# Differential attention layer followed by a retention layer, for two sequences

A Trainium2 kernel in Tile, and a series of changes to it. Each change is traced through the code, then its result is given.

The kernel records every instruction with `plan.op`, giving the keys it reads and writes, and `arrange` later picks the order in which the instructions are emitted. A `Buf` is one turn in a ring of `bufs` places; its first write waits for all users of the turn that held the place before it. Token tiles are normalised, nearly all in place, transposed on PE into PSUM banks, split into high and low float32r halves, and multiplied by weights in seven products per unit, each in three passes. Both layers walk heads and the two sequences `g`, with scores, weighting and output projection planned a few tiles apart, and `todo` holding postponed output steps. Loads and stores go through `dma`, whose `lands` value is only the planner's estimate of when the data arrives.

## The inputs

The reference program's inputs, by name, type and shape:

~~~text
x_prompt: float32 [1, 512, 1024]
x_sample: float32 [1, 512, 1024]
norm_g: float32 [2, 1024]
da_w_in: float32 [1, 1024, 8192]
da_lambda_q1: float32 [1, 128]
da_lambda_k1: float32 [1, 128]
da_lambda_q2: float32 [1, 128]
da_lambda_k2: float32 [1, 128]
da_subln_g: float32 [1, 256]
da_w_out: float32 [1, 2048, 1024]
ret_w_in: float32 [1, 1024, 6144]
ret_decay_fwd: float32 [1, 8]
ret_decay_bwd: float32 [1, 8]
ret_subln_g: float32 [1, 256]
ret_w_out: float32 [1, 2048, 1024]
final_norm_g: float32 [1024]
~~~

## The kernel

This version passes the check below. Parts that the changes do not touch are left out, as marked.

~~~python
import itertools
import math
from contextlib import ExitStack
import concourse.bass as bass
import concourse.tile as tile
from concourse import mybir
from concourse._compat import with_exitstack
F32 = mybir.dt.float32
F32R = mybir.dt.float32r
AF = mybir.ActivationFunctionType
ALU = mybir.AluOpType
AX = mybir.AxisListType
P = 128
S = 512
D = 1024
KT = D // P
NT = S // P
NH = 8
NG = 2
DI = 2048
SC = P ** -0.5
EPS = 1e-6
SUB_EPS = 1e-5
LAMBDA_INIT = 0.8 - 0.6 * math.exp(-0.3 * 0)
GUARD = (256 * SUB_EPS) ** -0.5
MAN = [mybir.EngineType.PE, mybir.EngineType.DVE, mybir.EngineType.Activation, mybir.EngineType.Pool,
       mybir.EngineType.SP]
ENGINES = ("PE", "ACT", "DVE", "POOL", "SP")
PASSES = ((0, 0), (0, 1), (1, 0))
WS_BUFS = 7
LAG = 4
B_OF = dict(P1="B11", P2="B21", P5="T1", P6="T2", P3="B22", P7="T3", P4="T4")
B_SLOT = dict(B11=0, B21=4, T1=8, T2=12, B22=16, T3=20, T4=24)
BANK_OF = dict(P1="x", P6="x", P7="x", P4="x", P5="z", P3="z", P2="y")
OPENS = ("P1", "P5", "P2")
BANKS = ("pj", "sc", "o", "tp")
SEQ = ("P1", "P2", "P5", "P6", "P3", "P7", "P4")
class Buf:
    def __init__(self, plan, tag, bufs, make):
        self.tag, self.make, self.tile = tag, make, None
        self.ring = plan.rings.setdefault(tag, [])
        self.nth = len(self.ring)
        self.ring.append(self)
        self.bufs = bufs
        self.users, self.first = [], None
        self.also = None
    @property
    def t(self):
        if self.tile is None:
            self.tile = self.make(self.nth % self.bufs)
        return self.tile
    def __getitem__(self, at):
        return self.t[at]
class Plan:
    WINDOW = 24
    AFTER = dict(PE=0.2, DVE=0.12, ACT=0.13, POOL=0.13, SP=0.0)
    SAME = dict(PE=0.0, DVE=0.11, ACT=0.11, POOL=0.0, SP=0.0)
    BUS = 380.0
    AHEAD = 15.0
    def __init__(self):
        self.rings, self.state, self.ops = {}, {}, []
        self.first = None
        self.lands = 2.0
    def op(self, eng, cost, fn, r=(), w=(), lands=0.0, kb=0, load=False, wait=0.0):
        n = len(self.ops)
        costs = eng if isinstance(eng, dict) else {eng: cost}
        preds, order = set(), set()
        for keys, writes in ((r, False), (w, True)):
            keys = [key if isinstance(key, tuple) else (key, None) for key in keys]
            keys += [(k.also, part) for k, part in keys if isinstance(k, Buf) and k.also]
            for thing, part in keys:
                parts = self.state.setdefault(id(thing), {"thing": thing})
                if isinstance(thing, Buf):
                    if thing.nth + thing.bufs < len(thing.ring):
                        late = thing.ring[thing.nth + thing.bufs]
                        assert late.first is None, f"{thing.tag} {thing.nth} is used after its place was taken"
                    if thing.first is None:
                        assert writes, f"{thing.tag} is read before it is written"
                        thing.first = n
                        if thing.nth:
                            before = thing.ring[thing.nth - 1].first
                            assert before is not None, f"{thing.tag}: places are taken out of turn"
                            order.add(before)
                        if thing.nth >= thing.bufs:
                            preds.update(thing.ring[thing.nth - thing.bufs].users)
                    elif thing.first != n:
                        order.add(thing.first)
                    if thing.tag in BANKS:
                        preds.update(u for u in thing.users if u != n and not (
                            len(costs) == 1 and costs.keys() == self.ops[u][0].keys()))
                    thing.users.append(n)
                for q, entry in parts.items():
                    if q == "thing" or not (part is None or q is None or q == part):
                        continue
                    if entry[0] is not None:
                        preds.add(entry[0])
                    if writes:
                        preds.update(entry[1])
                if writes:
                    if part is None:
                        for q in [q for q in parts if q != "thing"]:
                            del parts[q]
                    parts[part] = [n, []]
                else:
                    parts.setdefault(part, [None, []])[1].append(n)
        preds.discard(n)
        order.discard(n)
        if load and self.first is not None:
            order.add(self.first)
        order -= preds
        self.ops.append((costs, fn, sorted(preds), sorted(order), lands, kb, load, wait))
        return n
    def arrange(self, starts):
# ... lines 114 to 145 left out
        def known(n):
            for e in ops[n][0]:
                heapq.heappush(soon[e], (ready[n] + ops[n][7], n))
# ... lines 149 to 230 left out
):
# ... lines 232 to 235 left out
    cp = ctx.enter_context(tc.tile_pool(name="cp", bufs=1))
    ar = ctx.enter_context(tc.tile_pool(name="ar", bufs=1))
    wk = ctx.enter_context(tc.tile_pool(name="wk", bufs=1))
    pj = ctx.enter_context(tc.tile_pool(name="pj", bufs=1, space=bass.MemoryType.PSUM))
    sc = ctx.enter_context(tc.tile_pool(name="sc", bufs=1, space=bass.MemoryType.PSUM))
    dr = ctx.enter_context(tc.tile_pool(name="dr", bufs=1, space=bass.MemoryType.DRAM))
    SIZE = dict(raw=1024, st=1024, c=512, e=512, m=512, os=1024)
    places = {}
    cnt = [0]
    def view(pool, tag, i, size, shape, dt=F32):
        n = math.prod(shape[1:])
        if (tag, i) not in places:
# ... lines 248 to 251 left out
            else:
                places[tag, i] = pool.tile([P, size], F32, tag=f"{tag}{i}", name=f"{tag}_{i}", bufs=1)
# ... lines 254 to 261 left out
    def work(tag, shape, bufs, dt=F32, name=None):
        size = SIZE.get(tag, shape[1])
        return Buf(plan, tag, bufs, lambda i: view(wk, tag, i, size, shape, dt))
    PAD = 64
    gaps = [0] * (WS_BUFS - 1)
    arena = ar.tile([P, 18 * 1024 + 128], F32R, tag="arena", name="arena")
    rings, pads = [], []
    for i in range(WS_BUFS):
        rings.append(ar.tile([P, 1024 + 32], F32R, tag=f"ws{i}", name=f"ws_{i}"))
        if i < WS_BUFS - 1:
            pads.append(ar.tile([P, PAD - 32], F32, tag=f"pad{i}", name=f"pad_{i}"))
    def slot(n, shape, dt=F32R, shift=0):
        size = math.prod(shape[1:])
        at = None if n in (12, 13) or n >= 20 else n if n < 12 else n - 2
        if at is None:
            assert not shift
            cnt[0] += 1
            label = f"b_{cnt[0]}"
            return Buf(plan, f"b{n}", 1, lambda i: cp.tile(shape, dt, tag=f"b{n}", name=label))
        assert dt == F32R
        lo = at * 1024 + shift
        def make(i):
            t = arena[:, lo:lo + size]
            return t.rearrange("p (a b) -> p a b", a=shape[1]) if len(shape) == 3 else t
        b = Buf(plan, f"b{n}", 1, make)
        b.also = Buf(plan, f"edge{at + 1 if shift else at}", 1, None)
        return b
    def const(shape, tag, dt=F32, size=None):
        return Buf(plan, tag, 1, lambda i: view(cp, tag, i, size or math.prod(shape[1:]), shape, dt))
    def ws_t(shape, wide=False):
        def make(i):
            lo = 28 if wide else 0
            t = rings[i][:, lo:lo + 1024]
            if len(shape) == 3:
                return t.rearrange("p (a b) -> p a b", a=shape[1])
            return t.rearrange("p (a b c) -> p a b c", a=shape[1], b=shape[2])
        return Buf(plan, "ws", WS_BUFS, make)
    def raw_t(shape):
        return work("raw", shape, 4)
    def st_t(shape, name="st"):
        return work("st", shape, 3, name=name)
    def c_t(name="c"):
        return work("c", [P, S], 4, name=name)
    def e_t(name="e"):
        return work("e", [P, S], 8, name=name)
    def m_t(name="m"):
        return work("m", [P, S], 4, name=name)
    def os_t(dt=F32R, name="os"):
        return work("os", [P, 2, S], 3, dt, name)
    def col(n=1, tag="col", bufs=4):
        return work(tag, [P, n], bufs)
    BUFS = dict(pj=3, sc=2, o=2, tp=1)
    def bank(tag, name=None):
        return Buf(plan, tag, BUFS[tag], lambda i: view(pj if tag == "pj" else sc, tag, i, S, [P, S]))
    def dram(shape, name):
        return dr.tile(shape, F32, tag=name, name=name)
    def run(gen):
        for _ in gen:
            pass
    def step(gen, n=1):
        for _ in range(n):
            next(gen, None)
    def act(n, fn, r, w):
        plan.op("ACT", 0.1 + 0.00083 * n, fn, r, w)
    def dve(n, fn, r, w, wait=0.0):
        plan.op("DVE", 0.07 + 0.00104 * n, fn, r, w, wait=wait)
    def axpy(n, fn, r, w):
        plan.op("DVE", 0.13 + 0.00104 * n, fn, r, w)
    def pool(n, fn, r, w):
        plan.op("POOL", 0.15 + 0.0024 * n, fn, r, w)
    def evac(n, out, src, scale, r, w, each=0.00115):
        def fn(e):
            if e == "ACT":
                nc.scalar.activation(out(), src(), AF.Copy, scale=scale())
            else:
                nc.vector.tensor_scalar(out(), src(), scale(), None, op0=ALU.mult)
        plan.op(dict(DVE=0.07 + each * n, ACT=0.1 + 0.00092 * n), 0, fn, r, w)
    def pe(cost, fn, r, w, wait=0.0):
        plan.op("PE", cost, fn, r, w, wait=wait)
    def dma(out, in_, r, w, kb, eng=None, lands=None):
        lands = plan.lands if lands is None else lands
        q = eng or nc.sync
        plan.op("SP" if eng is None else "ACT", 0.62, lambda: q.dma_start(out(), in_()), r, w, lands=lands + kb / 200.0,
                kb=kb, load=any(isinstance(k[0] if isinstance(k, tuple) else k, Buf) for k in w))
    def hi_of(n, dst, src, r, w):
        act(n, lambda: nc.scalar.copy(dst(), src()), r, w)
    def lo_of(n, dst, src, hi, r, w):
        dve(n, lambda: nc.vector.tensor_tensor(dst(), src(), hi().bitcast(F32), op=ALU.subtract), r, w)
    ident = const([P, P], "ident")
    dma(lambda: ident.t, lambda: ident_in, [], [ident], 64, nc.scalar)
    plan.first = len(plan.ops) - 1
    mhalf = const([P, NT], "mhalf")
    dve(4, lambda: nc.vector.memset(mhalf.t, -0.5), [], [mhalf])
    rows = work("m", [P, P], 4, name="rows")
    gcol = const([P, 28], "gcol")
    dve(1, lambda: nc.vector.memset(gcol[:, 20:21], D * EPS), [], [(gcol, 4)])
    for i, (lo, hi, src) in enumerate((
            (0, 16, norm_g.rearrange("l (k p) -> (l k) p", p=P)),
            (16, 18, da_subln_g.rearrange("l (k p) -> (l k) p", p=P)),
            (18, 20, ret_subln_g.rearrange("l (k p) -> (l k) p", p=P)))):
        dma(lambda lo=lo, hi=hi: rows[lo:hi, :], lambda src=src: src, [], [(rows, i)], 8, nc.scalar)
    plan.first = None
    def gains(behind):
        gps = bank("pj", "gps")
        pe(0.1, lambda: nc.tensor.transpose(gps[:, 0:20], rows[0:20, :], ident[0:20, 0:20]),
           [rows, ident, behind], [gps])
        dve(8, lambda: nc.vector.tensor_copy(gcol[:, 0:8], gps[:, 0:8]), [gps], [(gcol, 0)])
        dve(8, lambda: nc.vector.tensor_scalar(gcol[:, 8:16], gps[:, 8:16], math.sqrt(D), None, op0=ALU.mult),
            [gps], [(gcol, 3)])
        dve(2, lambda: nc.vector.tensor_scalar(
            gcol[:, 16:18], gps[:, 16:18], 8.0 * (1.0 - LAMBDA_INIT) * GUARD, None, op0=ALU.mult), [gps], [(gcol, 1)])
        dve(2, lambda: nc.vector.tensor_scalar(gcol[:, 18:20], gps[:, 18:20], 8.0, None, op0=ALU.mult),
            [gps], [(gcol, 2)])
    def gain(layer, k):
        return gcol[:, layer * KT + k:layer * KT + k + 1]
    def load_tab(tab):
        c, s = const([P, S], "cos"), const([P, S], "sin")
        dma(lambda: c.t, lambda: tab[0], [], [c], 256)
        dma(lambda: s.t, lambda: tab[1], [], [s], 256)
        return c, s
    Bop = {}
    powers = const([P, NH, NT], "powers")
    def make_b(layer, source):
        def parts(name, k, hi, lo, r):
            t = slot(B_SLOT[name] + k, [P, 2, S])
            hi(lambda: t[:, 0, :], r, [(t, 0)])
            lo(lambda: t[:, 1, :], lambda: t[:, 0, :], r + [(t, 0)], [(t, 1)])
            Bop[name, k] = t
        def split(name, k, src, key):
            parts(name, k, lambda out, r, w: hi_of(S, out, src, r, w),
                  lambda out, hi, r, w: lo_of(S, out, src, hi, r, w), [key])
        def scaled(out, ps, scale, less, r, w):
            axpy(S, lambda: nc.vector.scalar_tensor_tensor(
                out(), ps.t, scale(), less(), op0=ALU.mult, op1=ALU.subtract), [ps, gcol] + r, w)
        def split_bank(name, k, ps, scale):
            parts(name, k, lambda out, r, w: plan.op(
                "ACT", 0.1 + 0.00092 * S,
                lambda: nc.scalar.activation(out(), ps.t, AF.Copy, scale=scale()), r + [gcol], w),
                lambda out, hi, r, w: scaled(out, ps, scale, lambda: hi().bitcast(F32), r[1:], w), [ps])
        def copy(out, ps, scale, late=()):
            evac(S, out[0], lambda: ps.t, scale, [ps, gcol, *late], [out[1]])
        def sub(out, a, b):
            dve(S, lambda: nc.vector.tensor_tensor(out[0](), a[0](), b[0](), op=ALU.subtract),
                [a[1], b[1]], [out[1]])
        def half(t, i):
            return (lambda: t[:, i, :]), (t, i)
        def whole(t):
            return (lambda: t.t), t
# ... lines 410 to 447 left out
    class Unit:
        def __init__(self, w, c0, kind, done, view=None):
            self.w, self.c0, self.kind, self.done = w, c0, kind, done
            self.view = view or (lambda r, i: r[:, :, i * P:(i + 1) * P])
            self.wide = kind == "wide"
            self.n_ws = 2 if self.wide else 1
            self.early, self.led = None, False
            self.tags = dict(x="pj", z="sc", y="o")
            self.ops, self.x, self.s = {}, {}, {}
            self.banks = {}
        def take(self, i, k):
            if (i, k) not in self.x:
                c0 = self.c0 + (256 * i if self.wide else 0)
                r = slot(self.early + k, [P, 4, 256], F32) if self.early is not None else raw_t([P, 4, 256])
                src = self.w[k * S:(k + 1) * S, c0:c0 + 256].rearrange("(k p) c -> p k c", p=P)
                if self is first_units[0] and k == 0:
                    for n in range(4):
                        dma(lambda n=n: r[:, 1 * n:1 * n + 1], lambda n=n: src[:, 1 * n:1 * n + 1], [], [(r, n)], 190)
                else:
                    dma(lambda: r.t, lambda: src, [], [r], 512)
                if self.wide:
                    self.x[i, k] = ((lambda: r.t), r)
                else:
                    for n in range(2):
                        self.x[n, k] = ((lambda n=n: self.view(r.t, n)), r)
            return self.x[i, k]
        def like(self, t):
            if self.wide or len(self.x[0, 0][0]().shape) == 3:
                return t
            return t.rearrange("p k (j i) -> p k j i", j=2)
        def prep(self, op):
            x = self.take
            n = 256 if self.wide else P
            def combine(a, b, fn):
                t = st_t([P, 4, n])
                out = ((lambda: self.like(t.t)), t)
                dve(4 * n, lambda: nc.vector.tensor_tensor(out[0](), a[0](), b[0](), op=fn), [a[1], b[1]], [t])
                return out
# ... lines 486 to 491 left out
            elif op == "P5":
                src = self.s[1] = combine(x(1, 0), x(1, 1), ALU.add)
            elif op == "P6":
                src = self.s[2] = combine(self.s[1], x(0, 0), ALU.subtract)
# ... lines 496 to 499 left out
            if self.wide:
                a, b = ws_t([P, 4, n], True), ws_t([P, 4, n], True)
                hi, lo = ((lambda: a.t), a), ((lambda: b.t), b)
            else:
                s = ws_t([P, 2, 4, n])
                hi, lo = ((lambda: s[:, 0]), (s, 0)), ((lambda: s[:, 1]), (s, 1))
            if op == "P1" and self is first_units[0]:
                for k in range(2):
                    ks = slice(2 * k, 2 * k + 2)
                    hi_of(2 * n, lambda ks=ks: self.like(hi[0]())[:, ks], lambda ks=ks: src[0]()[:, ks],
                          [(src[1], n) for n in (2 * k, 2 * k + 1)], [(s, (0, k))])
                    lo_of(2 * n, lambda ks=ks: self.like(lo[0]())[:, ks], lambda ks=ks: src[0]()[:, ks],
                          lambda ks=ks: self.like(hi[0]())[:, ks],
                          [*((src[1], n) for n in (2 * k, 2 * k + 1)), (s, (0, k))], [(s, (1, k))])
                self.ops[op] = (hi, lo)
                return
            hi_of(4 * n, lambda: self.like(hi[0]()), src[0], [src[1]], [hi[1]])
            lo_of(4 * n, lambda: self.like(lo[0]()), src[0], lambda: self.like(hi[0]()), [src[1], hi[1]], [lo[1]])
            self.ops[op] = (hi, lo)
            if op == "P2" and self.early is not None:
                self.early, self.x = None, {}
        def product(self, op, part=None):
            which = BANK_OF[op]
# ... lines 523 to 528 left out
            reads = [q[1] for q in a] + bt
            def pair(ps, ks=range(4)):
                for k in ks:
                    for i, (u, v) in enumerate(PASSES):
                        nc.tensor.matmul(
                            ps.t, a[u][0]()[:, k, :], bt[k][:, v, :], start=(opens and k == 0 and i == 0),
                            stop=(k == 3 and i == 2), skip_group_check=True)
# ... lines 536 to 548 left out
                    def piece(k, half):
                        here = slice(half * 256, half * 256 + 256)
                        for i, (u, v) in enumerate(PASSES):
                            nc.tensor.matmul(
                                ps[:, here], a[u][0]()[:, k, :], bt[k][:, v, here], start=(half + k + i == 0),
                                stop=(k == 3 and i == 2), skip_group_check=True)
# ... lines 555 to 573 left out
        def evac(self, op):
            n = 2 if self.wide else 1
            X, Z, Y = (self.banks.get(q) for q in "xzy")
# ... lines 577 to 615 left out
        def store(g, i, r):
            o = os_t()
            hi_of(S, lambda: o[:, 0, :], lambda: r.t, [r], [(o, 0)])
            lo_of(S, lambda: o[:, 1, :], lambda: r.t, lambda: o[:, 0, :], [r, (o, 0)], [(o, 1)])
            for j in range(2):
                dma(lambda j=j: dst[g][j, i * 64:(i + 1) * 64], lambda j=j: o[j * 64:(j + 1) * 64].bitcast(F32),
                    [o], [(dst[g], (i, j))], 256)
# ... lines 623 to 648 left out
                def fn(i=i, tp=tp):
                    for t in range(NT):
                        nc.tensor.transpose(tp[:, t * P:(t + 1) * P], r[i][:, t * P:(t + 1) * P], ident.t)
# ... lines 652 to 703 left out
    def projections(units, early):
        n = 2 + len(early)
        for u, place in zip(units[2:], early):
            u.early = place
        order = product_order(units, n)
        ready = 0
        for n, (u, op) in enumerate(order):
            while ready < len(order):
                v, p = order[ready]
                if sum(w.n_ws for w, _ in order[n:ready]) + v.n_ws > WS_BUFS:
                    break
                v.prep(p)
                ready += 1
            if units is first_units and n == len(order) - 1:
                u.product(op, 0)
                yield
                u.product(op, 1)
            else:
                u.product(op)
            u.evac(op)
            yield
    def weigh(y, sg, oT, c, scale=1.0):
        here = slice(c * 256, (c + 1) * 256)
        og, sq = c_t("og"), m_t("sq")
# ... lines 728 to 736 left out
        def fn():
            for t in range(2):
                nc.tensor.transpose(ps[:, t * P:(t + 1) * P], sq[:, t * P:(t + 1) * P], ident.t)
# ... lines 740 to 748 left out
    def new_oT(g):
        return [slot(16 + 2 * g + a, [P, 2, S], F32R, 128) for a in range(2)]
    def load_qk(src, i, shift):
        t = slot(i, [P, 2, S], F32R, shift)
        dma(lambda: t.t.bitcast(F32), lambda: src[0][src[1]], [src[0]], [t], 512)
        return t
# ... lines 755 to 762 left out
    def load_sg(src):
        t = os_t(F32, "sg")
        dma(lambda: t.t, lambda: src[:], [src], [t], 512)
        return t
    xN, wsn, halves, owed = {}, {}, {}, {}
    todo = []
    def fill(n, lag=0):
        for _ in range(n):
            if len(todo) > lag:
                todo.pop(0)()
    def new_xN(g, src):
        for t in range(NT):
            x = xN[g, t] = slot(20 + 4 * g + t, [P, D], F32)
            dma(lambda x=x: x.t, lambda t=t: src(t)[0], src(t)[1], [x], 512)
# ... lines 777 to 784 left out
    def out_step(w, h, g, t, i, o, rr, last, parts=1):
# ... lines 786 to 792 left out
        for p in range(parts):
# ... lines 794 to 796 left out
            def fn(here=here, ps=ps):
                m = 0
                for e in range(2):
                    for a, b in PASSES:
                        nc.tensor.matmul(ps[:, here], o[a][:, e, t * P:(t + 1) * P], u[b][:, e, here],
                                         start=(m == 0), stop=(m == 5))
                        m += 1
            pe(1.366 / parts, fn, [(o[0], t // 2), (o[1], t // 2), *u], [ps])
            half = x[:, i * S + p * n:i * S + (p + 1) * n]
            axpy(n, lambda half=half, here=here, ps=ps: nc.vector.scalar_tensor_tensor(
                half, ps[:, here], rr[:, t % 2:t % 2 + 1], half, op0=ALU.mult, op1=ALU.add),
                [ps, part, rr], [part])
            if h == NH - 1:
                last(g, t, i, half, n, part, i == 1 and p == parts - 1)
    def owe(w, h, g, t, o, rr, last):
        for i in range(2):
            owed[h, g] = owed.get((h, g), 0) + 1
            parts = 2 if w is wo2 and (h, g, t, i) == (NH - 1, NG - 1, NT - 1, 1) else 1
            todo.append(lambda i=i, parts=parts: out_step(w, h, g, t, i, o, rr, last, parts))
    def settle(h, g):
        while owed.get((h, g)):
            fill(1)
    def square(g, t, half, n, key):
        ss, jk = col(1, "ssf", 12), c_t("jk")
        act(n + 120, lambda: nc.scalar.activation(jk[:, 0:n], half, AF.Square, accum_out=ss.t), [key], [jk, ss])
        more = halves.get((g, t))
        act(80, lambda: nc.scalar.activation(
            ss.t, ss.t, AF.Identity, bias=more.t if more else gcol[:, 20:21]), [ss, more or (gcol, 4)], [ss])
        halves[g, t] = ss
    def row_norm(g, t):
        ss, r = halves.pop((g, t)), col(1, "rsf", 4)
        pool(200, lambda: nc.gpsimd.tensor_tensor(r.t, ss.t, mhalf[:, 0:1], op=ALU.pow), [ss, mhalf], [r])
        return r
    qk_d = {}
    v_d = {}
# ... lines 832 to 843 left out
    def half_view(r, i):
        return r.rearrange("p k (j two i) -> p k j two i", j=2, two=2)[:, :, :, i, :]
    def parity_view(r, i):
        return r.rearrange("p k (j i two) -> p k j i two", j=2, two=2)[:, :, :, :, i]
# ... lines 848 to 879 left out
    for g in range(NG):
# ... lines 881 to 886 left out
        if g == 0:
            tab = tuple(const([P, S], n) for n in ("cos", "sin"))
            first_units = units1(tab)
            first_units[2].early = 12
            next(u for u in first_units if u.wide).led = True
            for n, u in enumerate(first_units[:5]):
                u.tags = dict(x="pj" if n < 3 else "sc", z="o", y="o")
            first_units[-1].tags["z"] = "o"
            for u in first_units[:3]:
                u.take(0, 0)
            plan.first = None
    for i in range(2):
        dma(lambda i=i: tab[i].t, lambda i=i: rope_tab[i], [], [tab[i]], 256)
    TURN = itertools.cycle(["tp", "o", "sc", "o", "sc"])
    TURN2 = itertools.cycle(["tp", "o"])
    idle = e_t("idle")
    dve(128, lambda: nc.vector.memset(idle[:, 0:256], 0.0), [], [idle])
    warm = bank("sc", "warm")
    def warm_up(n, r=()):
        for _ in range(n):
            pe(0.6, lambda: nc.tensor.matmul(warm[:, 0:256], idle[:, 0:P], idle[:, 0:256], start=True, stop=True),
               [idle, *r], [warm])
    warm_up(10)
    gains(idle)
    def x_norm(g, t, late=()):
        ss, r = col(1, "ssf", 12), col(1, "rsf", 4)
        jk = slot(16 + t % 2, [P, D])
        x = xnat[g, t]
        if g == 0 and t in (0, 1):
            s2, h = col(1, "ssf", 12), [slice(0, S), slice(S, D)]
            act(S + 230, lambda: nc.scalar.activation(
                jk[:, h[0]], x[:, h[0]], AF.Square, scale=1.0 / math.sqrt(D), accum_out=ss.t), [x], [(jk, 0), ss])
            axpy(S, lambda: nc.vector.scalar_tensor_tensor(
                jk[:, h[1]], x[:, h[1]], 1.0 / D, x[:, h[1]], op0=ALU.mult, op1=ALU.mult, accum_out=s2.t), [x], [(jk, 1), s2])
            dve(60, lambda: nc.vector.tensor_scalar(ss.t, ss.t, s2.t, EPS, op0=ALU.add, op1=ALU.add), [ss, s2], [ss])
        else:
            act(1250, lambda: nc.scalar.activation(jk.t, x.t, AF.Square, accum_out=ss.t), [x, *late], [jk, ss])
            dve(60, lambda: nc.vector.tensor_scalar(ss.t, ss.t, 1.0 / D, EPS, op0=ALU.mult, op1=ALU.add), [ss], [ss])
        pool(200, lambda: nc.gpsimd.tensor_tensor(r.t, ss.t, mhalf[:, 0:1], op=ALU.pow), [ss, mhalf], [r])
        for i in range(2):
            here = slice(i * S, (i + 1) * S)
            evac(S, lambda here=here: x[:, here], lambda here=here: x[:, here], lambda: r.t, [(x, i), r], [(x, i)], 0.00058)
    def x_source(layer, tiles, turn):
        def source(g, k):
            ps = bank(turn(g), "xtp")
            xs_ = [tiles[g, t] for t in range(NT)]
            def fn():
                for t in range(NT):
                    nc.tensor.transpose(ps[:, t * P:(t + 1) * P], xs_[t][:, k * P:(k + 1) * P], ident.t)
            pe(0.44, fn, [ident] + [(x, k // 4) if layer == 0 else x for x in xs_], [ps])
            return ps, (lambda: gain(layer, k))
        return source
    turned = [[bank(next(TURN), "xtp") for _ in range(2)] for _ in range(2)]
    def first_piece(k, half):
        ps, src = turned[half][k // 2], slice(k % 2 * 256, k % 2 * 256 + 256)
        here = slice(half * 256, half * 256 + 256)
        if half == 0:
            Bop["B11", k] = slot(B_SLOT["B11"] + k, [P, 2, S])
# ... lines 945 to 949 left out
    for t in range(NT):
# ... lines 951 to 953 left out
        def turns(x=x, half=half, at=at):
            for k in range(4):
                lo = k % 2 * 256 + at
                nc.tensor.transpose(turned[half][k // 2][:, lo:lo + P], x[:, k * P:(k + 1) * P], ident.t)
        pe(0.44, turns, [ident, (x, 0)], [(ps, t) for ps in turned[half]])
        if half == 0:
            warm_up(2 if t else 1, [(x, 0)])
        if t % 2:
            for k in range(4):
                first_piece(k, half)
    source = x_source(0, xnat, lambda g: next(TURN2 if g else TURN))
    made = make_b(0, source)
    step(made, 8)
    proj = projections(first_units, (12, 20, 22))
    step(proj, 6)
    for t in range(NT):
        x_norm(1, t, [(Bop['B11', 3], (1, 1))])
    step(made, 4)
    step(proj, 2)
    step(made, 4)
    step(proj, 2)
    step(made, 4)
    run(made)
    step(proj, 56)
    lv = os_t(F32, "lv")
    for i, l in enumerate((lq1, lk1, lq2, lk2)):
        dma(lambda i=i: lv.t.rearrange("p a s -> p (a s)")[:, i * P:(i + 1) * P],
            lambda l=l: l[0:1, :].partition_broadcast(P), [], [(lv, i)], 64)
    dec = const([P, 2, NH], "dec")
    dma(lambda: dec[:, 0, :], lambda: decay_fwd[0:1, :].partition_broadcast(P), [], [(dec, 0)], 4)
    dma(lambda: dec[:, 1, :], lambda: decay_bwd[0:1, :].partition_broadcast(P), [], [(dec, 1)], 4)
    lp = work("m", [P, 2, P], 4, name="lp")
    for i in range(2):
        dve(P, lambda i=i: nc.vector.tensor_tensor(
            lp[:, i, :], lv.t.rearrange("p a s -> p (a s)")[:, 2 * i * P:(2 * i + 1) * P],
            lv.t.rearrange("p a s -> p (a s)")[:, (2 * i + 1) * P:(2 * i + 2) * P], op=ALU.mult), [lv], [(lp, i)])
    ls, neglam, lr = const([P, 2], "ls"), const([P, 1], "neglam"), const([P, 2, NH], "lr")
    dve(256, lambda: nc.vector.tensor_reduce(ls.t, lp.t, op=ALU.add, axis=AX.X), [lp], [ls])
# ... lines 992 to 1004 left out
    N = len(tiles)
    qk, vt, sg, oT = {}, {}, {}, {}
    st = [{} for _ in tiles]
    def fetch1(h, g, v=True):
        for j in range(2):
            for which in range(2):
                qk[h, g, j, which] = load_qk((qk_d[0, which, h, g], j), 6 * which + 2 * g + j, 64 * which)
        if v:
            fetch1_v(h, g)
    def fetch1_v(h, g):
        vt[h, g] = load_v(v_d[0, h, g], 10 + 4 * g, 64)
        sg[h, g] = load_sg(g_d[0, h, g])
# ... lines 1017 to 1022 left out
            def fn(s=s, q=q, k=k):
                for n, (a, b) in enumerate(PASSES):
                    nc.tensor.matmul(s.t, q[:, a, t * P:(t + 1) * P], k[:, b, :], start=(n == 0), stop=(n == 2))
            pe(0.685, fn, [q, k], [s])
            st[i]['s'].append(s)
    def row_max(i):
        st[i]['nm'] = []
        for s in st[i]['s']:
            m = col(tag="nm")
            dve(S, lambda s=s, m=m: nc.vector.tensor_reduce(m.t, s.t, op=ALU.max, axis=AX.X, negate=True), [s], [m])
            st[i]['nm'].append(m)
    def exps(i):
        p = slot(12 + i % 2, [P, 2, S], F32)
        if i % 2 == 0:
            st[i]['sm'] = col(4, "sm")
        sm, n = st[i - i % 2]['sm'], i % 2
        for j in range(2):
            s, m = st[i]['s'][j], st[i]['nm'][j]
            act(840, lambda j=j, s=s, m=m: nc.scalar.activation(
                p[:, j, :], s.t, AF.Exp, bias=m.t, accum_out=sm[:, 2 * j + n:2 * j + n + 1]), [s, m], [(p, j), (sm, (j, n))])
        st[i]['p'] = p
    def combine(i):
        p, sm, n = st[i]['p'], st[i - i % 2]['sm'], i % 2
        rc, cc = col(tag="rc"), col(tag="cc")
        on, eng = (pool, nc.gpsimd) if i >= NT else (dve, nc.vector)
        dve(2, lambda: nc.vector.reciprocal(rc.t, sm[:, 2 + n:3 + n]), [(sm, (1, n))], [rc])
        on(100, lambda: eng.tensor_scalar(
            cc.t, sm[:, n:n + 1], rc.t, neglam.t, op0=ALU.mult, op1=ALU.mult), [(sm, (0, n)), rc, neglam], [cc])
        axpy(S, lambda: nc.vector.scalar_tensor_tensor(
            p[:, 0, :], p[:, 1, :], cc.t, p[:, 0, :], op0=ALU.mult, op1=ALU.add), [p, cc], [p])
        if n:
            pool(40, lambda: nc.gpsimd.tensor_tensor(sm[:, 2:4], sm[:, 0:2], sm[:, 0:2], op=ALU.mult), [sm], [sm])
    def transp(i):
        p, n = st[i]['p'], i % 2
        tp = bank("pj" if n else "tp", "tpa")
        def fn():
            for j in range(NT):
                nc.tensor.transpose(tp[:, j * P:(j + 1) * P], p[:, 0, j * P:(j + 1) * P], ident.t)
        pe(0.44, fn, [p, ident], [tp])
        if n == 0:
            st[i]['aT'] = [slot(4 + u, [P, NT, 256], F32R, 28) for u in range(2)]
        aT, here = st[i - n]['aT'], slice(n * P, (n + 1) * P)
        src = lambda: tp.t.rearrange("p (j n) -> p j n", j=NT)
        hi_of(S, lambda: aT[0][:, :, here], src, [tp], [(aT[0], n)])
# ... lines 1067 to 1084 left out
    def weighed(i):
        h, g, t = tiles[i]
        sm = st[i]['sm']
        rr = norm_cols(st[i]['sq'], st[i]['o'], lambda ss: pool(60, lambda: nc.gpsimd.tensor_tensor(
            ss.t, ss.t, sm[:, 2:4], op=ALU.add), [ss, sm], [ss]))
        for n in range(2):
            owe(wo1, h, g, t + n, oT[h, g], rr, finished)
    def finished(g, t, i, half, n, key, end):
        square(g, t, half, n, key)
        if not end:
            return
        x = xN[g, t]
        dma(lambda: x_d[g, t][:], lambda: x.t, [x], [x_d[g, t]], 512)
        r = row_norm(g, t)
        if t == NT - 1:
            xN[g, t] = slot(28, [P, D], F32)
        q = xN[g, t]
        evac(D, lambda: q.t, lambda: x.t, lambda: r.t, [x, r], [q], 0.00058)
        if (g, t) == (1, 1):
            for place, n in ((2, 8),):
                todo[place:place] = [lambda: step(made, 1)] * n
    FIRST = 6
    def at(f, i, n):
        if 0 <= i < n:
            f(i)
    fetch1(0, 0)
    fetch1(0, 1, False)
    turns2 = itertools.chain(["sc", "o", "sc", "o"], itertools.cycle(["tp", "o"]))
    turns0 = itertools.cycle(['pj', 'sc', 'o'])
    made = make_b(1, x_source(1, xN, lambda g: next(turns2) if g else next(turns0)))
    def soften(i):
        at(scores, i, N)
        at(row_max, i, N)
        at(exps, i, N)
        at(combine, i, N)
    def leave(i):
        step(proj, GIVE.get(i, 0))
        if i < 5:
            if i in (2, 4):
                new_xN(i // 2 - 1, lambda t, g=i // 2 - 1: (xs[g][0, t * P:(t + 1) * P, :], []))
            if i == 3:
                fetch1_v(0, 1)
    GIVE = {0: 1, 1: 1, 2: 2, 3: 1}
    def fetch_next(i):
        if i < N and i % 4 == 2 and i > 4:
            nh, ng = tiles[i][0:2]
            if ng == 1 and nh + 1 < NH:
                fetch1(nh + 1, 0)
            elif ng == 0 and nh > 0:
                fetch1(nh, 1)
# ... lines 1135 to 1139 left out
        leave(i)
        if not i % 2 or i < 3:
            fill(1, LAG)
        at(transp, i - 1, N)
        fill(1, LAG)
        if i % 2 == 0 and i > 3:
            at(weighed, i - 4, N)
        fetch_next(i)
    for i in range(FIRST, N + 4, 2):
        if i == N:
            plan.lands = 4.0
        soften(i)
        lag = max(0, min(LAG, i // 2 - 5))
        fill(2, lag)
        if i == FIRST:
            transp(i - 1)
        soften(i + 1)
        fill(2, lag)
        at(av, i - 2, N)
        at(transp, i, N)
# ... lines 1160 to 1164 left out
    tab2 = load_tab(rot_tab)
    second_units = units2(tab2)
    for n, u in enumerate(second_units[:5]):
        u.tags = dict(x="pj" if n < 3 else "sc", z="o", y="o")
    proj = projections(second_units, (12, 20, 22))
    step(made, 4)
    step(proj, 6)
    step(made, 4)
    step(proj, 4)
    step(made, 4)
    run(made)
    plan.lands = 2.0
    step(proj, 7 * len(second_units) - 10 - 3 - 14)
    plan.lands = 4.0
    step(proj, 14)
    blocks = [(h, g) for h in range(NH) for g in range(NG)]
    NB = len(blocks)
    qk, vt, sg, oT = {}, {}, {}, {}
    Fs, aTs, sqs = {}, {}, {}
    kts, Ss = {}, {}
    def fetch2(b):
        h, g = blocks[b]
        for which in range(2):
            qk[b, which] = load_qk((qk_d[1, which, h - h % 2, g], h % 2), (4, 8)[which] + b % 2, (28, 64)[which])
        keys = len(plan.ops) - 1
        vt[b] = load_v(v_d[1, h, g], 2 * (b % 2), 0)
        t = kts[b] = slot(6 + b % 2, [P, 2, S], F32R, 36)
        dma(lambda: t.t.bitcast(F32), lambda: kt_d[h, g].rearrange("a p c -> p a c"), [kt_d[h, g]], [t], 512)
        sg[b] = load_sg(g_d[1, h, g])
        return keys
# ... lines 1195 to 1212 left out
    def score2(b, c):
# ... lines 1214 to 1225 left out
        F = Fs[h]
# ... lines 1227 to 1233 left out
    def state2(b, c):
        s = bank("tp", "state")
        kt, v_ = kts[b], vt[b]
        def fn():
            for j in range(2):
                for i, (u, v) in enumerate(PASSES):
                    t = 2 * c + j
                    nc.tensor.matmul(s[:, 0:256], kt[:, u, t * P:(t + 1) * P], v_[v][:, t, :],
                                     start=(j == 0 and i == 0), stop=(j == 1 and i == 2))
# ... lines 1243 to 1245 left out
        S_ = Ss[b]
# ... lines 1247 to 1280 left out
    def weighed2(b, c):
        h, g = blocks[b]
        rr = norm_cols(sqs[b, c], bank("tp", "rows"), lambda ss: pool(60, lambda: nc.gpsimd.tensor_scalar(
            ss.t, ss.t, 256 * SUB_EPS, None, op0=ALU.add), [ss], [ss]))
        for n in range(2):
            owe(wo2, h, g, 2 * c + n, oT[h, g], rr, final_norm)
    def final_norm(g, t, i, half, n, key, end):
        square(g, t, half, n, key)
        final = g == NG - 1 and t == NT - 1
# ... lines 1290 to 1320 left out
    def ahead(b, c):
        yield state2(b, 1 - c)
        yield score2(b, c)
# ... lines 1324 to 1326 left out
    decay(0)
    fin = [const([P, S], n) for n in ("cos", "sin")]
    for i in range(2):
        dma(lambda i=i: fin[i].t,
            lambda i=i: final_norm_g.rearrange("(o n) -> o n", o=1)[0:1, i * S:(i + 1) * S].partition_broadcast(P),
            [], [fin[i]], 256)
        act(S, lambda i=i: nc.scalar.activation(fin[i].t, fin[i].t, AF.Copy, scale=math.sqrt(D)), [fin[i]], [fin[i]])
    chunks = [(b, c) for b in range(NB) for c in range(2)]
    N2 = len(chunks)
    wsn.clear()
    owed.clear()
    nxt = ahead(0, 0)
    step(nxt, 1)
    step(proj, 1)
    step(nxt, 1)
    step(proj, 1)
    new_xN(0, lambda t: (x_d[0, t][:], [x_d[0, t]]))
    for i in range(N2 + 1):
        if i == 4:
            plan.lands = 2.0
        if i < N2:
            b, c = chunks[i]
            if c == 0 and b + 1 < NB and blocks[b + 1][1] == 0:
                decay(blocks[b + 1][0])
            if i + 1 < N2:
                nxt = ahead(*chunks[i + 1])
                fill(2, LAG)
                step(nxt, 2)
            fill(1, LAG)
            av2(b, c)
            if i == N2 - 1:
                for n in range(2):
                    f = fin_ps[n] = bank("sc", "fin")
                    act(S, lambda f=f, n=n: nc.scalar.copy(f.t, fin[n].t), [fin[n]], [f])
            if i == 0:
                step(proj, 1)
                new_xN(1, lambda t: (x_d[1, t][:], [x_d[1, t]]))
            if c == 1 and b + 2 < NB:
# ... lines 1365 to 1371 left out
_INS = ['x_prompt', 'x_sample', 'norm_g', 'da_w_in', 'da_lambda_q1', 'da_lambda_k1', 'da_lambda_q2',
        'da_lambda_k2', 'da_subln_g', 'da_w_out', 'ret_w_in', 'ret_decay_fwd', 'ret_decay_bwd',
        'ret_subln_g', 'ret_w_out', 'final_norm_g']
_OUTS = [((1, S, D), 'float32'), ((1, S, D), 'float32')]
def _tables():
    import numpy as np
    pos = np.arange(S, dtype=np.float32)[:, None]
    def tab(inv):
        ang = (pos * inv[None, :].astype(np.float32)).astype(np.float32).astype(np.float64)
        c = np.cos(ang).astype(np.float32).T
        s = np.sin(ang).astype(np.float32).T
        return np.ascontiguousarray(np.stack([np.concatenate([c, c]), np.concatenate([s, s])]))
# ... lines 1384 to 1392 left out
    dist = np.concatenate([tok - p, tok - P - p, np.tile(far, (P, 1)), np.tile(ends, (1, NH))], axis=1)
    return [("rope", tab(inv1)), ("rot", tab(inv2)), ("ident", np.eye(P, dtype=np.float32)),
            ("dist", np.ascontiguousarray(dist.astype(np.float32)))]
def kernel(**inputs):
# ... lines 1397 to 1404 left out
    for name, a in named:
        arrays[f"in_{name}_dram"] = a
        args.append(nc.dram_tensor(f"in_{name}_dram", a.shape, _mybir.dt.from_np(a.dtype), kind="ExternalInput").ap())
    for i, (shape, dtype) in enumerate(_OUTS):
        dt = _mybir.dt.from_np(_np.dtype(dtype))
        args.append(nc.dram_tensor(f"out_{i}_dram", shape, dt, kind="ExternalOutput").ap())
# ... lines 1411 to 1416 left out
~~~

## The check

Each version is built for the chip and then run in the instruction-level simulator with its race detector on. The run must end, and the outputs must be finite and agree with the reference within bounds. A version can fail by a data race (a PSUM bank conflict among them), a semaphore race, a deadlock, NaN or inf, wrong values, a read of memory that it has not written, or a refusal by the build. The simulator fills memory that was never written with NaN and refuses most reads of bytes that still belong to an earlier tile. Tile gives a tile its slot at its first write; tiles of one tag take their slots in the order in which the code first writes them, while other ready work may be reordered; a deadlock over slots is found when the kernel is built.

## Change 1, to the kernel above

~~~diff
--- before.py
+++ after.py
@@ -60,7 +60,6 @@
     def __init__(self):
         self.rings, self.state, self.ops = {}, {}, []
         self.first = None
-        self.lands = 2.0
     def op(self, eng, cost, fn, r=(), w=(), lands=0.0, kb=0, load=False, wait=0.0):
         n = len(self.ops)
         costs = eng if isinstance(eng, dict) else {eng: cost}
@@ -338,8 +337,7 @@
         plan.op(dict(DVE=0.07 + each * n, ACT=0.1 + 0.00092 * n), 0, fn, r, w)
     def pe(cost, fn, r, w, wait=0.0):
         plan.op("PE", cost, fn, r, w, wait=wait)
-    def dma(out, in_, r, w, kb, eng=None, lands=None):
-        lands = plan.lands if lands is None else lands
+    def dma(out, in_, r, w, kb, eng=None, lands=2.0):
         q = eng or nc.sync
         plan.op("SP" if eng is None else "ACT", 0.62, lambda: q.dma_start(out(), in_()), r, w, lands=lands + kb / 200.0,
                 kb=kb, load=any(isinstance(k[0] if isinstance(k, tuple) else k, Buf) for k in w))
@@ -352,6 +350,8 @@
     plan.first = len(plan.ops) - 1
     mhalf = const([P, NT], "mhalf")
     dve(4, lambda: nc.vector.memset(mhalf.t, -0.5), [], [mhalf])
+    minus1 = const([P, 1], "minus1")
+    dve(1, lambda: nc.vector.memset(minus1.t, -1.0), [], [minus1])
     rows = work("m", [P, P], 4, name="rows")
     gcol = const([P, 28], "gcol")
     dve(1, lambda: nc.vector.memset(gcol[:, 20:21], D * EPS), [], [(gcol, 4)])
@@ -460,11 +460,8 @@
                 c0 = self.c0 + (256 * i if self.wide else 0)
                 r = slot(self.early + k, [P, 4, 256], F32) if self.early is not None else raw_t([P, 4, 256])
                 src = self.w[k * S:(k + 1) * S, c0:c0 + 256].rearrange("(k p) c -> p k c", p=P)
-                if self is first_units[0] and k == 0:
-                    for n in range(4):
-                        dma(lambda n=n: r[:, 1 * n:1 * n + 1], lambda n=n: src[:, 1 * n:1 * n + 1], [], [(r, n)], 190)
-                else:
-                    dma(lambda: r.t, lambda: src, [], [r], 512)
+                first = k == 0 and self in first_units[:3]
+                dma(lambda: r.t, lambda: src, [], [r], 512, None, (3.9, 4.6, 5.3)[first_units.index(self)] if first else 2.0)
                 if self.wide:
                     self.x[i, k] = ((lambda: r.t), r)
                 else:
@@ -506,11 +503,10 @@
             if op == "P1" and self is first_units[0]:
                 for k in range(2):
                     ks = slice(2 * k, 2 * k + 2)
-                    hi_of(2 * n, lambda ks=ks: self.like(hi[0]())[:, ks], lambda ks=ks: src[0]()[:, ks],
-                          [(src[1], n) for n in (2 * k, 2 * k + 1)], [(s, (0, k))])
+                    hi_of(2 * n, lambda ks=ks: self.like(hi[0]())[:, ks], lambda ks=ks: src[0]()[:, ks], [src[1]],
+                          [(s, (0, k))])
                     lo_of(2 * n, lambda ks=ks: self.like(lo[0]())[:, ks], lambda ks=ks: src[0]()[:, ks],
-                          lambda ks=ks: self.like(hi[0]())[:, ks],
-                          [*((src[1], n) for n in (2 * k, 2 * k + 1)), (s, (0, k))], [(s, (1, k))])
+                          lambda ks=ks: self.like(hi[0]())[:, ks], [src[1], (s, (0, k))], [(s, (1, k))])
                 self.ops[op] = (hi, lo)
                 return
             hi_of(4 * n, lambda: self.like(hi[0]()), src[0], [src[1]], [hi[1]])
@@ -912,7 +908,7 @@
         ss, r = col(1, "ssf", 12), col(1, "rsf", 4)
         jk = slot(16 + t % 2, [P, D])
         x = xnat[g, t]
-        if g == 0 and t in (0, 1):
+        if g == 0 and t in (0, 1, 2):
             s2, h = col(1, "ssf", 12), [slice(0, S), slice(S, D)]
             act(S + 230, lambda: nc.scalar.activation(
                 jk[:, h[0]], x[:, h[0]], AF.Square, scale=1.0 / math.sqrt(D), accum_out=ss.t), [x], [(jk, 0), ss])
@@ -966,9 +962,9 @@
     step(made, 8)
     proj = projections(first_units, (12, 20, 22))
     step(proj, 6)
+    step(made, 4)
     for t in range(NT):
         x_norm(1, t, [(Bop['B11', 3], (1, 1))])
-    step(made, 4)
     step(proj, 2)
     step(made, 4)
     step(proj, 2)
@@ -1045,7 +1041,11 @@
         p, sm, n = st[i]['p'], st[i - i % 2]['sm'], i % 2
         rc, cc = col(tag="rc"), col(tag="cc")
         on, eng = (pool, nc.gpsimd) if i >= NT else (dve, nc.vector)
-        dve(2, lambda: nc.vector.reciprocal(rc.t, sm[:, 2 + n:3 + n]), [(sm, (1, n))], [rc])
+        if i >= NT:
+            pool(200, lambda: nc.gpsimd.tensor_tensor(rc.t, sm[:, 2 + n:3 + n], minus1.t, op=ALU.pow),
+                 [(sm, (1, n)), minus1], [rc])
+        else:
+            dve(2, lambda: nc.vector.reciprocal(rc.t, sm[:, 2 + n:3 + n]), [(sm, (1, n))], [rc])
         on(100, lambda: eng.tensor_scalar(
             cc.t, sm[:, n:n + 1], rc.t, neglam.t, op0=ALU.mult, op1=ALU.mult), [(sm, (0, n)), rc, neglam], [cc])
         axpy(S, lambda: nc.vector.scalar_tensor_tensor(
@@ -1110,8 +1110,7 @@
     fetch1(0, 0)
     fetch1(0, 1, False)
     turns2 = itertools.chain(["sc", "o", "sc", "o"], itertools.cycle(["tp", "o"]))
-    turns0 = itertools.cycle(['pj', 'sc', 'o'])
-    made = make_b(1, x_source(1, xN, lambda g: next(turns2) if g else next(turns0)))
+    made = make_b(1, x_source(1, xN, lambda g: next(turns2) if g else "pj"))
     def soften(i):
         at(scores, i, N)
         at(row_max, i, N)
@@ -1146,8 +1145,6 @@
             at(weighed, i - 4, N)
         fetch_next(i)
     for i in range(FIRST, N + 4, 2):
-        if i == N:
-            plan.lands = 4.0
         soften(i)
         lag = max(0, min(LAG, i // 2 - 5))
         fill(2, lag)
@@ -1173,10 +1170,7 @@
     step(proj, 4)
     step(made, 4)
     run(made)
-    plan.lands = 2.0
-    step(proj, 7 * len(second_units) - 10 - 3 - 14)
-    plan.lands = 4.0
-    step(proj, 14)
+    step(proj, 7 * len(second_units) - 10 - 3)
     blocks = [(h, g) for h in range(NH) for g in range(NG)]
     NB = len(blocks)
     qk, vt, sg, oT = {}, {}, {}, {}
@@ -1342,8 +1336,6 @@
     step(proj, 1)
     new_xN(0, lambda t: (x_d[0, t][:], [x_d[0, t]]))
     for i in range(N2 + 1):
-        if i == 4:
-            plan.lands = 2.0
         if i < N2:
             b, c = chunks[i]
             if c == 0 and b + 1 < NB and blocks[b + 1][1] == 0:
~~~

The change loads the first weight tile in one DMA, fixes `lands` per call, splits `x_norm` for a third tile, moves `step(made, 4)` ahead of the `x_norm(1, t, ...)` loop, uses POOL `pow` for some reciprocals, and keeps layer-1 `g == 0` transposes in `pj`. Two things are to be checked: whether every `made` step transposes `xnat` tiles already normalised, and whether `rc` holds 1/`sm` before `cc` reads it.

`x_norm` scales a tile in place: its closing loop writes `(x, i)` as `x` times `r.t`. For g = 1 this happens in the loop over `x_norm(1, t, ...)`, which now comes after `step(made, 4)`. After the first eight steps `B11` and `B21`, slots 0 to 7, are filled from g = 0; `finished` likewise queues eight steps at `(g, t) == (1, 1)`, with tiles 2 and 3 of g = 1 still to come. The next four make `T1`, slots 8 to 11, the first operand that needs g = 1, through `source(1, k)` for k = 0 to 3.

`op` takes dependencies in call order. These transposes depend on the load of `xnat[1, t]`, and the scaling written later waits for them as earlier readers. The banks therefore hold rows without `r`, while later steps, k = 4 to 7, read scaled rows. Nothing races; the order itself is wrong.

For `i >= NT`, `on` is `pool`, the `pow` with -1.0 writes `rc`, and `cc` reads that key, so `rc` is 1/`sm` in time. The second sequence's projections mix raw and normalised channels, so its output is wrong.

Verdict: it gives wrong values.

Result: the version gave wrong values.

~~~text
output 0 (1, 512, 1024): relative error 5.357e-06 (under 2e-2 is asked for); farthest at (0, 241, 1013): 1.4887908697128296 for 1.4887146949768066
output 1 (1, 512, 1024): relative error 5.955e-02 (under 2e-2 is asked for); farthest at (0, 167, 205): -0.24951434135437012 for 0.7740299701690674
~~~

## Change 2, to the kernel above

This one passes the check and is taken as given; a later change starts from it.

~~~diff
--- before.py
+++ after.py
@@ -1173,10 +1173,7 @@
     step(proj, 4)
     step(made, 4)
     run(made)
-    plan.lands = 2.0
-    step(proj, 7 * len(second_units) - 10 - 3 - 14)
-    plan.lands = 4.0
-    step(proj, 14)
+    step(proj, 7 * len(second_units) - 10 - 3)
     blocks = [(h, g) for h in range(NH) for g in range(NG)]
     NB = len(blocks)
     qk, vt, sg, oT = {}, {}, {}, {}
@@ -1342,8 +1339,6 @@
     step(proj, 1)
     new_xN(0, lambda t: (x_d[0, t][:], [x_d[0, t]]))
     for i in range(N2 + 1):
-        if i == 4:
-            plan.lands = 2.0
         if i < N2:
             b, c = chunks[i]
             if c == 0 and b + 1 < NB and blocks[b + 1][1] == 0:
~~~

## Change 3, on top of change 2

This one passes the check and is taken as given; a later change starts from it.

~~~diff
--- before.py
+++ after.py
@@ -60,7 +60,6 @@
     def __init__(self):
         self.rings, self.state, self.ops = {}, {}, []
         self.first = None
-        self.lands = 2.0
     def op(self, eng, cost, fn, r=(), w=(), lands=0.0, kb=0, load=False, wait=0.0):
         n = len(self.ops)
         costs = eng if isinstance(eng, dict) else {eng: cost}
@@ -338,8 +337,7 @@
         plan.op(dict(DVE=0.07 + each * n, ACT=0.1 + 0.00092 * n), 0, fn, r, w)
     def pe(cost, fn, r, w, wait=0.0):
         plan.op("PE", cost, fn, r, w, wait=wait)
-    def dma(out, in_, r, w, kb, eng=None, lands=None):
-        lands = plan.lands if lands is None else lands
+    def dma(out, in_, r, w, kb, eng=None, lands=2.0):
         q = eng or nc.sync
         plan.op("SP" if eng is None else "ACT", 0.62, lambda: q.dma_start(out(), in_()), r, w, lands=lands + kb / 200.0,
                 kb=kb, load=any(isinstance(k[0] if isinstance(k, tuple) else k, Buf) for k in w))
@@ -352,6 +350,8 @@
     plan.first = len(plan.ops) - 1
     mhalf = const([P, NT], "mhalf")
     dve(4, lambda: nc.vector.memset(mhalf.t, -0.5), [], [mhalf])
+    minus1 = const([P, 1], "minus1")
+    dve(1, lambda: nc.vector.memset(minus1.t, -1.0), [], [minus1])
     rows = work("m", [P, P], 4, name="rows")
     gcol = const([P, 28], "gcol")
     dve(1, lambda: nc.vector.memset(gcol[:, 20:21], D * EPS), [], [(gcol, 4)])
@@ -460,11 +460,8 @@
                 c0 = self.c0 + (256 * i if self.wide else 0)
                 r = slot(self.early + k, [P, 4, 256], F32) if self.early is not None else raw_t([P, 4, 256])
                 src = self.w[k * S:(k + 1) * S, c0:c0 + 256].rearrange("(k p) c -> p k c", p=P)
-                if self is first_units[0] and k == 0:
-                    for n in range(4):
-                        dma(lambda n=n: r[:, 1 * n:1 * n + 1], lambda n=n: src[:, 1 * n:1 * n + 1], [], [(r, n)], 190)
-                else:
-                    dma(lambda: r.t, lambda: src, [], [r], 512)
+                first = k == 0 and self in first_units[:3]
+                dma(lambda: r.t, lambda: src, [], [r], 512, None, (3.9, 4.6, 5.3)[first_units.index(self)] if first else 2.0)
                 if self.wide:
                     self.x[i, k] = ((lambda: r.t), r)
                 else:
@@ -506,11 +503,10 @@
             if op == "P1" and self is first_units[0]:
                 for k in range(2):
                     ks = slice(2 * k, 2 * k + 2)
-                    hi_of(2 * n, lambda ks=ks: self.like(hi[0]())[:, ks], lambda ks=ks: src[0]()[:, ks],
-                          [(src[1], n) for n in (2 * k, 2 * k + 1)], [(s, (0, k))])
+                    hi_of(2 * n, lambda ks=ks: self.like(hi[0]())[:, ks], lambda ks=ks: src[0]()[:, ks], [src[1]],
+                          [(s, (0, k))])
                     lo_of(2 * n, lambda ks=ks: self.like(lo[0]())[:, ks], lambda ks=ks: src[0]()[:, ks],
-                          lambda ks=ks: self.like(hi[0]())[:, ks],
-                          [*((src[1], n) for n in (2 * k, 2 * k + 1)), (s, (0, k))], [(s, (1, k))])
+                          lambda ks=ks: self.like(hi[0]())[:, ks], [src[1], (s, (0, k))], [(s, (1, k))])
                 self.ops[op] = (hi, lo)
                 return
             hi_of(4 * n, lambda: self.like(hi[0]()), src[0], [src[1]], [hi[1]])
@@ -912,7 +908,7 @@
         ss, r = col(1, "ssf", 12), col(1, "rsf", 4)
         jk = slot(16 + t % 2, [P, D])
         x = xnat[g, t]
-        if g == 0 and t in (0, 1):
+        if g == 0 and t in (0, 1, 2):
             s2, h = col(1, "ssf", 12), [slice(0, S), slice(S, D)]
             act(S + 230, lambda: nc.scalar.activation(
                 jk[:, h[0]], x[:, h[0]], AF.Square, scale=1.0 / math.sqrt(D), accum_out=ss.t), [x], [(jk, 0), ss])
@@ -1110,8 +1106,7 @@
     fetch1(0, 0)
     fetch1(0, 1, False)
     turns2 = itertools.chain(["sc", "o", "sc", "o"], itertools.cycle(["tp", "o"]))
-    turns0 = itertools.cycle(['pj', 'sc', 'o'])
-    made = make_b(1, x_source(1, xN, lambda g: next(turns2) if g else next(turns0)))
+    made = make_b(1, x_source(1, xN, lambda g: next(turns2) if g else "pj"))
     def soften(i):
         at(scores, i, N)
         at(row_max, i, N)
@@ -1146,8 +1141,6 @@
             at(weighed, i - 4, N)
         fetch_next(i)
     for i in range(FIRST, N + 4, 2):
-        if i == N:
-            plan.lands = 4.0
         soften(i)
         lag = max(0, min(LAG, i // 2 - 5))
         fill(2, lag)
~~~

## Change 4, on top of change 3

~~~diff
--- before.py
+++ after.py
@@ -461,7 +461,7 @@
                 r = slot(self.early + k, [P, 4, 256], F32) if self.early is not None else raw_t([P, 4, 256])
                 src = self.w[k * S:(k + 1) * S, c0:c0 + 256].rearrange("(k p) c -> p k c", p=P)
                 first = k == 0 and self in first_units[:3]
-                dma(lambda: r.t, lambda: src, [], [r], 512, None, (3.9, 4.6, 5.3)[first_units.index(self)] if first else 2.0)
+                dma(lambda: r.t, lambda: src, [], [r], 512, None, (4.2, 4.9, 5.6)[first_units.index(self)] if first else 2.0)
                 if self.wide:
                     self.x[i, k] = ((lambda: r.t), r)
                 else:
@@ -908,16 +908,8 @@
         ss, r = col(1, "ssf", 12), col(1, "rsf", 4)
         jk = slot(16 + t % 2, [P, D])
         x = xnat[g, t]
-        if g == 0 and t in (0, 1, 2):
-            s2, h = col(1, "ssf", 12), [slice(0, S), slice(S, D)]
-            act(S + 230, lambda: nc.scalar.activation(
-                jk[:, h[0]], x[:, h[0]], AF.Square, scale=1.0 / math.sqrt(D), accum_out=ss.t), [x], [(jk, 0), ss])
-            axpy(S, lambda: nc.vector.scalar_tensor_tensor(
-                jk[:, h[1]], x[:, h[1]], 1.0 / D, x[:, h[1]], op0=ALU.mult, op1=ALU.mult, accum_out=s2.t), [x], [(jk, 1), s2])
-            dve(60, lambda: nc.vector.tensor_scalar(ss.t, ss.t, s2.t, EPS, op0=ALU.add, op1=ALU.add), [ss, s2], [ss])
-        else:
-            act(1250, lambda: nc.scalar.activation(jk.t, x.t, AF.Square, accum_out=ss.t), [x, *late], [jk, ss])
-            dve(60, lambda: nc.vector.tensor_scalar(ss.t, ss.t, 1.0 / D, EPS, op0=ALU.mult, op1=ALU.add), [ss], [ss])
+        act(1250, lambda: nc.scalar.activation(jk.t, x.t, AF.Square, accum_out=ss.t), [x, *late], [jk, ss])
+        dve(60, lambda: nc.vector.tensor_scalar(ss.t, ss.t, 1.0 / D, EPS, op0=ALU.mult, op1=ALU.add), [ss], [ss])
         pool(200, lambda: nc.gpsimd.tensor_tensor(r.t, ss.t, mhalf[:, 0:1], op=ALU.pow), [ss, mhalf], [r])
         for i in range(2):
             here = slice(i * S, (i + 1) * S)
@@ -1041,7 +1033,11 @@
         p, sm, n = st[i]['p'], st[i - i % 2]['sm'], i % 2
         rc, cc = col(tag="rc"), col(tag="cc")
         on, eng = (pool, nc.gpsimd) if i >= NT else (dve, nc.vector)
-        dve(2, lambda: nc.vector.reciprocal(rc.t, sm[:, 2 + n:3 + n]), [(sm, (1, n))], [rc])
+        if i >= NT:
+            pool(200, lambda: nc.gpsimd.tensor_tensor(rc.t, sm[:, 2 + n:3 + n], minus1.t, op=ALU.pow),
+                 [(sm, (1, n)), minus1], [rc])
+        else:
+            dve(2, lambda: nc.vector.reciprocal(rc.t, sm[:, 2 + n:3 + n]), [(sm, (1, n))], [rc])
         on(100, lambda: eng.tensor_scalar(
             cc.t, sm[:, n:n + 1], rc.t, neglam.t, op0=ALU.mult, op1=ALU.mult), [(sm, (0, n)), rc, neglam], [cc])
         axpy(S, lambda: nc.vector.scalar_tensor_tensor(
~~~

The change raises the landing estimates of the first three weight loads, computes every `x_norm` sum with one ACT square, and takes the reciprocal in `combine` by POOL `pow` with `minus1` when `i >= NT`. Two things are to be checked: whether `rc` holds 1/`sm` on POOL before `cc` is computed from it, and whether `ss` in the single-square path equals the mean square plus `EPS` for every tile.

In `combine`, `on, eng` is `(pool, nc.gpsimd)` for `i >= NT`, the same test that selects the `pow`. The `pow` reads `(sm, (1, n))`, the ACT sum of exponentials from `exps`, and `minus1`, set to -1.0 by a DVE memset, and writes `rc`. The next op reads the key `rc`, so `preds` holds the `pow`. Both are [P, 1] operations. The Trainium skill, "GPSIMD Engine Reference", states that core k serves partitions 16k to 16k+15 of every instruction, so each core reads back only partitions it wrote itself. `cc` is therefore `sm[:, n]` times 1/`sm[:, 2 + n]` times `neglam`, up to rounding the value the DVE reciprocal gave.

In `x_norm` one ACT `Square` over the 1024 columns of `x.t` sums into `ss` through `accum_out`. The DVE op then forms `ss` times `1.0 / D` plus `EPS`, and depends on the ACT write through the key `ss`. The POOL `pow` with -0.5 depends on that in turn. This is the mean square plus `EPS` for all tiles of both sequences. The figures 4.2, 4.9 and 5.6 enter only the landing estimate.

Verdict: it passes the check.

Result: the version passed the check.

## Change 5, to the kernel above

~~~diff
--- before.py
+++ after.py
@@ -506,11 +506,10 @@
             if op == "P1" and self is first_units[0]:
                 for k in range(2):
                     ks = slice(2 * k, 2 * k + 2)
-                    hi_of(2 * n, lambda ks=ks: self.like(hi[0]())[:, ks], lambda ks=ks: src[0]()[:, ks],
-                          [(src[1], n) for n in (2 * k, 2 * k + 1)], [(s, (0, k))])
+                    hi_of(2 * n, lambda ks=ks: self.like(hi[0]())[:, ks], lambda ks=ks: src[0]()[:, ks], [src[1]],
+                          [(s, (0, k))])
                     lo_of(2 * n, lambda ks=ks: self.like(lo[0]())[:, ks], lambda ks=ks: src[0]()[:, ks],
-                          lambda ks=ks: self.like(hi[0]())[:, ks],
-                          [*((src[1], n) for n in (2 * k, 2 * k + 1)), (s, (0, k))], [(s, (1, k))])
+                          lambda ks=ks: self.like(hi[0]())[:, ks], [src[1], (s, (0, k))], [(s, (1, k))])
                 self.ops[op] = (hi, lo)
                 return
             hi_of(4 * n, lambda: self.like(hi[0]()), src[0], [src[1]], [hi[1]])
@@ -912,16 +911,8 @@
         ss, r = col(1, "ssf", 12), col(1, "rsf", 4)
         jk = slot(16 + t % 2, [P, D])
         x = xnat[g, t]
-        if g == 0 and t in (0, 1):
-            s2, h = col(1, "ssf", 12), [slice(0, S), slice(S, D)]
-            act(S + 230, lambda: nc.scalar.activation(
-                jk[:, h[0]], x[:, h[0]], AF.Square, scale=1.0 / math.sqrt(D), accum_out=ss.t), [x], [(jk, 0), ss])
-            axpy(S, lambda: nc.vector.scalar_tensor_tensor(
-                jk[:, h[1]], x[:, h[1]], 1.0 / D, x[:, h[1]], op0=ALU.mult, op1=ALU.mult, accum_out=s2.t), [x], [(jk, 1), s2])
-            dve(60, lambda: nc.vector.tensor_scalar(ss.t, ss.t, s2.t, EPS, op0=ALU.add, op1=ALU.add), [ss, s2], [ss])
-        else:
-            act(1250, lambda: nc.scalar.activation(jk.t, x.t, AF.Square, accum_out=ss.t), [x, *late], [jk, ss])
-            dve(60, lambda: nc.vector.tensor_scalar(ss.t, ss.t, 1.0 / D, EPS, op0=ALU.mult, op1=ALU.add), [ss], [ss])
+        act(1250, lambda: nc.scalar.activation(jk.t, x.t, AF.Square, accum_out=ss.t), [x, *late], [jk, ss])
+        dve(60, lambda: nc.vector.tensor_scalar(ss.t, ss.t, 1.0 / D, EPS, op0=ALU.mult, op1=ALU.add), [ss], [ss])
         pool(200, lambda: nc.gpsimd.tensor_tensor(r.t, ss.t, mhalf[:, 0:1], op=ALU.pow), [ss, mhalf], [r])
         for i in range(2):
             here = slice(i * S, (i + 1) * S)
~~~

The change makes the first unit's P1 split read its whole source buffer key, not quarter keys, and computes every `x_norm` sum of squares with one ACT instruction over the full row. Two things are to be checked: whether the whole-key reads of `src[1]` wait for all four partial DMAs into `r`, and whether `ss` equals the mean square plus `EPS` before `pow` reads it for tiles 0 and 1.

The four DMAs of `take` write `(r, 0)` to `(r, 3)`, so the state of `r` has four parts, each with its own writer. The split now reads `[src[1]]`, which `op` turns into part `None`. For a `None` part the test `part is None or q is None or q == part` matches every `q`, and `preds.add(entry[0])` collects all four DMAs for each `hi_of` and `lo_of`. The slices `ks` they compute are unchanged. The first half now waits for quarters 2 and 3 as well, which costs time only.

For tiles 0 and 1, one ACT `Square` over all 1024 columns sums into `ss`, reading `x` whole and so waiting for all that filled it. The DVE op multiplies by `1.0 / D` and adds `EPS`. The removed path summed the same squares in two halves, each already divided by `D`, so the value is the same up to rounding. Through the key `ss`, the DVE op follows the ACT write and the POOL `pow` follows the DVE op. `jk` is only written, in slot 16 or 17, whose one-place ring orders its turns.

Verdict: it passes the check.

Result: the version passed the check.

## Change 6, to the kernel above

~~~diff
--- before.py
+++ after.py
@@ -460,11 +460,8 @@
                 c0 = self.c0 + (256 * i if self.wide else 0)
                 r = slot(self.early + k, [P, 4, 256], F32) if self.early is not None else raw_t([P, 4, 256])
                 src = self.w[k * S:(k + 1) * S, c0:c0 + 256].rearrange("(k p) c -> p k c", p=P)
-                if self is first_units[0] and k == 0:
-                    for n in range(4):
-                        dma(lambda n=n: r[:, 1 * n:1 * n + 1], lambda n=n: src[:, 1 * n:1 * n + 1], [], [(r, n)], 190)
-                else:
-                    dma(lambda: r.t, lambda: src, [], [r], 512)
+                first = k == 0 and self in first_units[:3]
+                dma(lambda: r.t, lambda: src, [], [r], 512, None, (4.2, 4.9, 5.6)[first_units.index(self)] if first else 2.0)
                 if self.wide:
                     self.x[i, k] = ((lambda: r.t), r)
                 else:
~~~

The change loads the first unit's first weight tile with one DMA in place of four, and passes explicit landing estimates for the weight loads of all units. Two things are to be checked: whether the P1 split's reads of `(src[1], n)` depend on the DMA that writes `r` under its whole key, and whether the order `arrange` picks from the new estimates keeps the turns of the `raw` places.

The one DMA writes `[r]`, so `op` stores its index under part `None` of `r`. The split reads `(src[1], n)` for n in `(2 * k, 2 * k + 1)`, where `take` sets that key to the same `r`. For each read the loop meets `q` equal to `None`, the test `part is None or q is None or q == part` holds, and the DMA enters `preds`. Both `hi_of` and `lo_of` thus follow the full 512 KB load, and no quarter is read unloaded; `r.t` and `src` cover the same [P, 4, 256].

A `raw` ring has four places. `take` creates its `Buf` and plans the load directly after it, so turns are first written in the order of creation. Each load after the first carries the preceding turn's `first` in `order`, and from the fifth turn on the place's former `users` in `preds`. The values 4.2, 4.9, 5.6 and 2.0 go only into the tuple's landing field, which neither list consults. `first_units.index(self)` is evaluated only when `first` is true, so other units simply take 2.0. Every place is still retaken only behind its readers.

Verdict: it passes the check.

Result: the version passed the check.
